# A change to a kernel

A Trainium2 kernel in raw Bass. Each change is traced through the code before it is run; then its result is given, and at the end why.

## The inputs

From the reference program:

~~~python
D_MODEL = 1024
BATCH = 1
SEQ = 512
DEPTH = 2
D_MIX = D_MODEL
D_CONV = D_MIX // 2
CONV_WIDTH = 31
CONV_PAD = CONV_WIDTH // 2
HEAD_DIM = 64
N_Q_HEADS = (D_MIX - D_CONV) // HEAD_DIM
N_KV_HEADS = 2
GQA_GROUP = N_Q_HEADS // N_KV_HEADS
D_ATTN = N_Q_HEADS * HEAD_DIM
D_KV = N_KV_HEADS * HEAD_DIM
D_IN = 2 * D_CONV + D_ATTN + 2 * D_KV
WINDOW = 128
BLOCK = 128
D_FF = 2816
EPS = 1e-6
kernel_name = "hybrid_conformer_conv_swa_alibi_macaron"
_drawn_inputs = setup_inputs
def setup_inputs(seed: int = 0) -> dict:
    key = jax.random.key(seed)
    ks = jax.random.split(key, 24)
    f32 = jnp.float32
    def nrm(k, shape, scale):
        return jax.random.normal(k, shape, f32) * scale
    def gain(k, shape):
        return 1.0 + 0.02 * jax.random.normal(k, shape, f32)
    return {
        "x": jax.random.normal(ks[0], (BATCH, SEQ, D_MODEL), f32),
        "ffn1_norm": gain(ks[1], (DEPTH, D_MODEL)),
        "ffn1_w_gate": nrm(ks[2], (DEPTH, D_MODEL, D_FF), D_MODEL ** -0.5),
        "ffn1_w_up": nrm(ks[3], (DEPTH, D_MODEL, D_FF), D_MODEL ** -0.5),
        "ffn1_w_down": nrm(ks[4], (DEPTH, D_FF, D_MODEL), D_FF ** -0.5),
        "mix_norm": gain(ks[5], (DEPTH, D_MODEL)),
        "w_in": nrm(ks[6], (DEPTH, D_MODEL, D_IN), D_MODEL ** -0.5),
        "conv_w": nrm(ks[7], (DEPTH, CONV_WIDTH, D_CONV), CONV_WIDTH ** -0.5),
        "conv_b": nrm(ks[8], (DEPTH, D_CONV), 0.01),
        "conv_ln_g": gain(ks[9], (DEPTH, D_CONV)),
        "conv_ln_b": nrm(ks[10], (DEPTH, D_CONV), 0.01),
        "attn_sink": nrm(ks[11], (DEPTH, N_Q_HEADS), 0.5),
        "out_norm_conv": gain(ks[12], (DEPTH, D_CONV)),
        "out_norm_attn": gain(ks[13], (DEPTH, D_ATTN)),
        "w_out": nrm(ks[14], (DEPTH, D_MIX, D_MODEL), D_MIX ** -0.5),
        "ffn2_norm": gain(ks[15], (DEPTH, D_MODEL)),
        "ffn2_w_gate": nrm(ks[16], (DEPTH, D_MODEL, D_FF), D_MODEL ** -0.5),
        "ffn2_w_up": nrm(ks[17], (DEPTH, D_MODEL, D_FF), D_MODEL ** -0.5),
        "ffn2_w_down": nrm(ks[18], (DEPTH, D_FF, D_MODEL), D_FF ** -0.5),
        "final_norm": gain(ks[19], (D_MODEL,)),
    }
def setup_inputs(seed=0):
    import zlib
    import numpy as np
    out = dict(_drawn_inputs(seed))
    spreads = {}
    factors = {'ffn1_norm': 4.496,
     'conv_b': 3.895,
     'conv_ln_g': 12.707,
     'conv_ln_b': 27.69,
     'out_norm_conv': 18.704,
     'out_norm_attn': 16.702,
     'ffn2_norm': 7.03,
     'final_norm': 8.002}
    for name, (base, spread) in spreads.items():
        noise = np.random.default_rng([zlib.crc32(name.encode()), seed]).standard_normal(out[name].shape)
        drawn = base * np.exp(spread * noise) if base else spread * noise
        out[name] = __import__('jax').numpy.asarray(drawn.astype(out[name].dtype))
    for name, factor in factors.items():
        out[name] = (out[name] * factor).astype(out[name].dtype)
    return out
~~~

## The kernel

This version passes the check below. Parts that the changes do not touch are left out, as marked.

~~~python
import math
from contextlib import ExitStack
import numpy as np
import concourse.bass as bass
from concourse import mybir
P = 128
D_MODEL, SEQ, DEPTH, D_FF = 1024, 512, 2, 2816
D_CONV, CONV_WIDTH, HEAD_DIM = 512, 31, 64
N_Q_HEADS, N_KV_HEADS = 8, 2
GROUP = N_Q_HEADS // N_KV_HEADS
CONV_PAD = CONV_WIDTH // 2
EPS = 1e-6
MASKED = 1e30
ND = D_MODEL // P
NF = D_FF // P
NC = D_CONV // P
NB = SEQ // P
RING = 4
LINE = 64
BANKS = 4
DOWN = (6, 6, 5, 5)
assert sum(DOWN) == NF
IN_TILES = ["g0", "a0", "g1", "a1", "g2", "a2", "g3", "a3", "k", "q0", "q1", "q2", "q3", "v"]
# ... lines 24 to 29 stand in the diff
FFN_TURNS, MIX_TURNS = 2 * NF, 24
LAYER_TURNS = 2 * FFN_TURNS + MIX_TURNS
OUT_A_TURN, OUT_C_TURN = 16, 24
SCALED = [t for t, name in enumerate(IN_TILES) if name[0] in "gkq"]
assert LAYER_SLOTS % RING == 0 and LAYER_TURNS % BANKS == 0
STATS = ["ffn1", "mix", "mean", "var", "attn", "conv", "ffn2"]
ROOTS = ["ffn1", "mix", "var", "attn", "conv", "ffn2"]
BY_TOKEN = ["var", "attn", "conv"]
G_MIX, G_FFN2, G_NEXT = 0, 8, 16
CONV_W = 24
CONV_B = CONV_W + NC * CONV_WIDTH
LN_G, LN_B, G_CONV, G_ATTN = CONV_B + 4, CONV_B + 8, CONV_B + 12, CONV_B + 16
SINK = CONV_B + 20
N_PAR = SINK + N_Q_HEADS
# ... lines 44 to 48 left out
def keys_of(b):
    first = max(0, b - 1)
# ... lines 51 to 56 left out
UNITS = [(g, c) for g in range(N_GROUPS) for c in range(GROUP)]
LEAD = 3 * GROUP
# ... lines 59 to 65 left out
def attention_turns():
    turns = [("scores", *unit) for unit in UNITS[:LEAD]]
# ... lines 68 to 95 left out
def encoder(nc, xT, first_gain, params, w_gu, w_down, w_in, w_out, out):
    with ExitStack() as ctx:
        def sb(name, shape, dt=F32, stack=ctx, align=32):
            return stack.enter_context(nc.sbuf_tensor(name, shape, dt, align_bytes=align))
        def sem(name):
            return ctx.enter_context(nc.semaphore(name))
        zero = sb("zero", [P, 1])
        std_token = sb("std_token", [P, NB])
        rstd_token = sb("rstd_token", [P, 2, NB])
        q_scale = sb("q_scale", [P, NC])
        eps = sb("eps", [P, 1])
        gain0 = sb("gain0", [P, ND])
        par = sb("par", [P, N_PAR])
# ... lines 109 to 117 left out
        xs_hi = sb("xs_hi", [P, ND, SEQ], F32R)
        xs_lo = sb("xs_lo", [P, ND, SEQ], F32R)
# ... lines 120 to 122 left out
        work = sb("work", [P, BANKS, SEQ])
        sq = sb("sq", [P, SEQ])
        sq_sum = sb("sq_sum", [P, SEQ])
        pool_taps = sb("pool_taps", [P, SEQ])
        std = sb("std", [P, SEQ])
        rstd = sb("rstd", [P, SEQ])
        dist = sb("dist", [P, 3 * P])
        ident = sb("ident", [P, P])
# ... lines 131 to 154 left out
        LN_BANK = [6, 3, 6, 2]
# ... lines 156 to 158 left out
        with ExitStack() as region:
            result = sb("result", [P, ND, SEQ], F32, region)
# ... lines 161 to 163 left out
        bank = [ctx.enter_context(nc.psum_tensor(f"bank{i}", [P, SEQ], F32)) for i in range(8)]
        side_bank = bank[7]
# ... lines 166 to 173 left out
        hi_made = sem("hi_made")
        split = sem("split")
        used = sem("used")
# ... lines 177 to 183 left out
        x_summed = sem("x_summed")
        x_kept = sem("x_kept")
        x_half = sem("x_half")
        x_hi_made = sem("x_hi_made")
        x_split = sem("x_split")
# ... lines 189 to 191 left out
        spread = sem("spread")
        rstd_copied = sem("rstd_copied")
        squared = sem("squared")
        sq_added = sem("sq_added")
# ... lines 196 to 200 left out
        small_made = sem("small_made")
# ... lines 202 to 229 left out
        y_hi_made = sem("y_hi_made")
        y_split = sem("y_split")
        y_squared = sem("y_squared")
        centred = sem("centred")
        ln_scaled = sem("ln_scaled")
# ... lines 235 to 240 stand in the diff
        def turn_no(l, n):
            return l * LAYER_TURNS + n
        def stat_no(l, name):
            return l * len(STATS) + STATS.index(name)
        def root_no(l, name):
            return l * len(ROOTS) + ROOTS.index(name)
        def spread_no(l, name):
            return l * len(BY_TOKEN) + BY_TOKEN.index(name)
        def scaled_no(l, t):
            return l * len(SCALED) + SCALED.index(t)
        def prep_no(l, which):
            return l * 3 + which
# ... lines 253 to 256 left out
        FFNS = [(0, 0, 0, 0, "ffn1"), (FFN_SLOTS + MIX_SLOTS, FFN_TURNS + MIX_TURNS, NF, 2, "ffn2")]
        MIX_S, MIX_T = FFN_SLOTS, FFN_TURNS
        stat_bank = {"ffn1": side_bank, "mix": side_bank, "ffn2": side_bank, "attn": side_bank, "mean": bank[3], "var": bank[2], "conv": bank[3]}
# ... lines 260 to 265 left out
        V_SLOT = BANKS - 1
        block = ctx.enter_context(nc.Block())
        @block.sync
        def _(sp):
            def load(l, n, r, src, width):
                sp.wait_ge(split, slot_no(l, n) + 1)
                sp.dma_start(stage[:, r, 0:width], src).then_inc(landed[r], 16)
            def ffn_loads(l, which, base):
                with sp.Fori(0, 2 * NF // RING) as i:
                    for j in range(RING):
                        src = w_gu[bass.ds(l, 1), which, bass.ds(i * RING + j, 1)]
                        load(l, base + i * RING + j, j, src.rearrange("o t p n -> p (o t n)"), 8 * P)
                if which == 0:
                    sp.wait_ge(x_split, prep_no(l, 0) * ND + ND)
                    sp.dma_start(par[:], params[bass.ds(l, 1)].rearrange("o p n -> p (o n)")).then_inc(par_landed, 16)
                with sp.Fori(0, ND) as m:
                    at = 0
                    for j, count in enumerate(DOWN):
                        src = w_down[bass.ds(l, 1), which, bass.ds(m, 1), :, at:at + count * P]
                        load(l, base + 2 * NF + m * 4 + j, j, src.rearrange("o t p n -> p (o t n)"), count * P)
                        at += count * P
            with sp.Fori(0, DEPTH) as l:
                ffn_loads(l, 0, 0)
                for s, (t, *half) in enumerate(IN_SLOTS):
                    width = 4 * P if half else 8 * P
                    start = 4 * P * half[0] if half else 0
                    src = w_in[bass.ds(l, 1), t, :, start:start + width].rearrange("o p n -> p (o n)")
                    load(l, MIX_S + s, s % RING, src, width)
                for s in range(8):
                    src = w_out[bass.ds(l, 1), s].rearrange("o p n -> p (o n)")
# ... lines 296 to 303 stand in the diff
        def _(pool):
            pool.sem_inc(split, 1)
            nc.gpsimd.iota(dist_int[:], pattern=[[-1, 3 * P]], base=P, channel_multiplier=1).then_inc(consts_p, 1)
            nc.gpsimd.memset(ident[:], 0.0).then_inc(consts_p, 1)
            pool.wait_ge(consts_p, 2)
            nc.gpsimd.affine_select(out=ident[:], in_=ident[:], compare_op=ALU.not_equal, fill=1.0, base=0,
                                    pattern=[[-1, P]], channel_multiplier=1).then_inc(consts_p, 1)
            pool.wait_ge(consts_v, 3)
            nc.gpsimd.affine_select(out=dist[:], in_=dist[:], compare_op=ALU.is_ge, fill=MASKED, base=0,
                                    pattern=[[1, 3 * P]], channel_multiplier=-1).then_inc(consts_p, 1)
            pool.wait_ge(consts_p, 4)
            nc.gpsimd.affine_select(out=dist[:], in_=dist[:], compare_op=ALU.is_ge, fill=MASKED, base=2 * P,
                                    pattern=[[-1, 3 * P]], channel_multiplier=1).then_inc(consts_p, 1)
            def low(l, n, r):
                pool.wait_ge(hi_made, slot_no(l, n) + 1)
                nc.gpsimd.tensor_tensor(w_lo[:, r, :], stage[:, r, :], w_hi[:, r, :].bitcast(F32),
                                        ALU.subtract).then_inc(split, 1)
            def add_square(prep, m, first=False, of=sq):
                pool.wait_ge(squared, prep * ND + m + 1)
                if not first:
                    pool.wait_ge(sq_added, prep * ND + m)
                start = zero[:, 0:1].to_broadcast([P, SEQ])
                nc.gpsimd.tensor_tensor(sq_sum[:], start if first else sq_sum[:], of[:],
                                        ALU.add).then_inc(sq_added, 1)
            def ffn_steps(l, base, next_prep, last):
                with pool.Fori(0, NF // 2) as i:
                    for j in range(4):
                        low(l, base + i * 4 + j + RING, j)
                at = base + 2 * NF
                for j in range(4):
                    low(l, at + RING + j, j)
                add_square(next_prep, 0, first=True)
                with pool.Fori(1, ND - 1) as m:
                    for j in range(4):
                        low(l, at + m * 4 + RING + j, j)
                    add_square(next_prep, m)
                if not last:
                    for j in range(4):
                        low(l, at + ND * 4 + j, j)
                    add_square(next_prep, ND - 1)
            pool.wait_ge(small_made, 1)
            pool.wait_ge(x_landed[2], 16)
            pool.sem_inc(split, RING - 1)
            with pool.Fori(0, DEPTH) as l:
# ... lines 348 to 364 left out
                def sink_args(b):
                    pool.wait_ge(scores_taken, l * N_UNITS + (b + 1) * 2 * GROUP)
                    nc.gpsimd.tensor_tensor(sink_arg[:, 2 * b:2 * b + 2, :].rearrange("p g c -> p (g c)"),
                                            neg_max[:, 2 * b:2 * b + 2, :].rearrange("p g c -> p (g c)"),
                                            par[:, SINK:SINK + N_Q_HEADS], ALU.add).then_inc(sink_ready, 1)
# ... lines 370 to 417 left out
                for s in range(4):
                    low(l, MIX_S + 16 + s + RING, s % RING)
                    for m in (2 * s, 2 * s + 1):
                        pool.wait_ge(evicted, turn_no(l, MIX_T + OUT_A_TURN + m) + 1 + BANKS)
                        nc.gpsimd.tensor_tensor(x[:, m, :], x[:, m, :], work[:, m % BANKS, :],
                                                ALU.add).then_inc(x_half, 1)
                for s in range(4):
                    for m in (2 * s, 2 * s + 1):
# ... lines 426 to 431 stand in the diff
                act.wait_ge(landed[r], uses * 16 + 16)
                act.wait_ge(used, slot_no(l, n) + 1)
                nc.scalar.activation(w_hi[:, r, :], stage[:, r, :], ACT.Copy).then_inc(hi_made, 1)
            def uses_of(l, n, r):
                return l * (LAYER_SLOTS // RING) + n
            def root(l, name, by_token=False):
                act.wait_ge(stat_made, stat_no(l, name) + 1)
                act.wait_ge(rstd_made, root_no(l, name) + 1)
                to, source = (std_token[:], stat_bank[name][:, 0:NB]) if by_token else (std[:], stat_bank[name][:])
                count = D_CONV if name in ("attn", "var", "conv") else D_MODEL
                nc.scalar.activation(to, source, ACT.Sqrt, bias=eps[:], scale=1.0 / count).then_inc(std_made, 1)
            def ffn_steps(l, base, turns, name, last):
                root(l, name)
                with act.Fori(0, NF // 2) as i:
                    for j in range(2):
                        f = i * 2 + j
                        high(l, base + f * 2 + RING, 2 * j, uses_of(l, base // RING + 1 + i, 0))
                        act.wait_ge(evicted, turn_no(l, turns + f * 2) + 1 + BANKS)
                        nc.scalar.activation(work[:, 2 * j, :], work[:, 2 * j, :], ACT.Silu).then_inc(silu_made, 1)
                        high(l, base + f * 2 + 1 + RING, 2 * j + 1, uses_of(l, base // RING + 1 + i, 0))
                at = base + 2 * NF
                def down(m):
                    for j in range(4):
                        high(l, at + m * 4 + RING + j, j, uses_of(l, at // RING + 1 + m, 0))
                with act.Fori(0, ND - 1) as m:
                    down(m)
                if not last:
                    down(ND - 1)
# ... lines 460 to 463 left out
            act.wait_ge(small_made, 1)
            nc.scalar.activation(std_token[:, 0:1], zero[:], ACT.Copy).then_inc(table_loaded, 1)
            act.wait_ge(gain_landed, 16)
            for m in range(ND):
                if m % 2 == 0:
                    act.wait_ge(x_landed[m // 2], 16)
                if m >= len(FIRST_BANKS):
                    act.wait_ge(x_split, m - len(FIRST_BANKS) + 1)
                nc.scalar.activation(gained_bank(m)[:], x[:, m, :], ACT.Copy,
                                     scale=gain0[:, m:m + 1]).then_inc(x_gained, 1)
                if m >= BY_VECTOR:
                    act.wait_ge(x_gained, m + 1)
                    nc.scalar.activation(xs_hi[:, m, :], gained_bank(m)[:], ACT.Copy).then_inc(x_high, 1)
                if m == 1:
                    high(0, 0, 0, 0)
                elif m == 5:
# ... lines 480 to 490 stand in the diff
                def tile_ready(t):
                    act.wait_ge(evicted, turn_no(l, MIX_T + t) + 1 + BANKS)
                def scaled_ready(t):
                    act.wait_ge(scaled, scaled_no(l, t) + 1)
                def gate_tanh(t):
                    scaled_ready(t)
                    nc.scalar.activation(in_bank(t)[:], in_bank(t)[:], ACT.Tanh, scale=0.5).then_inc(tanh_made, 1)
                def high_qk(t, hi):
                    scaled_ready(t)
                    nc.scalar.activation(hi, in_bank(t)[:], ACT.Copy).then_inc(qk_hi, 1)
                def high_k(t):
                    scaled_ready(t)
                    for kv in range(N_KV_HEADS):
                        rows = slice(HEAD_DIM * kv, HEAD_DIM * (kv + 1))
                        nc.scalar.activation(k_hi[rows, kv, :], in_bank(t)[rows, :], ACT.Copy).then_inc(qk_hi, 1)
# ... lines 506 to 517 left out
                def keep_factors(b):
# ... lines 519 to 521 left out
                    nc.scalar.activation(token_factors[:], att_bank("spread", b, 0)[:], ACT.Copy).then_inc(factors_kept, 1)
                def products(first, count):
                    for n in range(first, first + count):
# ... lines 525 to 530 left out
                        to = y_conv[:, c, :] if t == 0 else product[add % 3][:]
                        nc.scalar.activation(to, glu[:, c, V_TAPS + t:V_TAPS + t + SEQ], ACT.Copy,
                                             scale=par[:, at:at + 1]).then_inc(tap_product, 1)
                def keep_turned(g, c):
# ... lines 535 to 539 left out
                    nc.scalar.activation(pt[:, g % 2, 0:n, c, :], src, ACT.Copy).then_inc(pt_made, 1)
# ... lines 541 to 575 left out
                def high_attention(c, half):
                    at = slice(half * SEQ // 2, (half + 1) * SEQ // 2)
                    nc.scalar.activation(xs_hi[:, c, at], y_attn[:, c, at], ACT.Copy,
                                         scale=par[:, G_ATTN + c:G_ATTN + c + 1]).then_inc(y_hi_made, 1)
# ... lines 580 to 603 left out
                for c in range(NC):
                    nc.scalar.activation(squares[:, c, :], y_attn[:, c, :], ACT.Square).then_inc(y_squared, 1)
                def activate_channels(c):
                    to = bank[LN_BANK[c]][:]
# ... lines 608 to 610 left out
                    nc.scalar.activation(to, y_conv[:, c, :], ACT.Silu,
                                         bias=par[:, LN_B + c:LN_B + c + 1],
                                         scale=par[:, LN_G + c:LN_G + c + 1]).then_inc(ln_silu, 1)
                    act.wait_ge(ln_silu, l * NC + c + 1)
                    nc.scalar.activation(y_hi[:, c, :], to, ACT.Copy,
                                         scale=par[:, G_CONV + c:G_CONV + c + 1]).then_inc(y_hi_made, 1)
                def square_results(c):
                    nc.scalar.activation(glu[:, c, CONV_PAD:CONV_PAD + SEQ], bank[LN_BANK[c]][:],
                                         ACT.Square).then_inc(y_squared, 1)
# ... lines 620 to 628 left out
                for m in range(ND):
                    act.wait_ge(x_made, l * ND + m + 1)
                    new_x = in_bank(m)[:]
                    nc.scalar.activation(x[:, m, :], new_x, ACT.Copy).then_inc(x_copied, 1)
                    nc.scalar.activation(xs_hi[:, m, :], new_x, ACT.Copy,
                                         scale=par[:, G_FFN2 + m:G_FFN2 + m + 1]).then_inc(x_hi_made, 1)
                    act.wait_ge(sq_added, prep_no(l, 2) * ND + max(m - 1, 0))
                    act.wait_ge(x_copied, l * ND + m + 1)
                    nc.scalar.activation(x_square[m % 2][:], x[:, m, :], ACT.Square).then_inc(squared, 1)
# ... lines 638 to 644 stand in the diff
            dve.sem_inc(rstd_made, 1)
            nc.vector.memset(ones[:], 1.0).then_inc(consts_v, 1)
            dve.wait_ge(consts_p, 1)
            nc.vector.tensor_copy(dist[:], dist_int[:]).then_inc(consts_v, 1)
            dve.wait_ge(consts_v, 2)
            nc.vector.tensor_scalar(dist_neg[:], dist[:], -1.0, None, ALU.mult)
            nc.vector.memset(eps[:], EPS)
            nc.vector.memset(zero[:], 0.0)
# ... lines 653 to 656 left out
            dve.drain().then_inc(small_made, 1)
            dve.wait_ge(small_made, 1)
            nc.vector.tensor_tensor(dist[:], dist[:], dist_neg[:], ALU.max).then_inc(consts_v, 1)
            def split_x(prep, m, gain, gain_at):
                dve.wait_ge(x_hi_made, prep * ND + m + 1)
                nc.vector.scalar_tensor_tensor(chunk(xs_lo, m), chunk(x, m), column(gain, gain_at + m),
                                               chunk(xs_hi, m).bitcast(F32), ALU.mult,
                                               ALU.subtract).then_inc(x_split, 1)
            def recip(l, name):
                dve.wait_ge(std_made, root_no(l, name) + 1)
                nc.vector.reciprocal(rstd[:], std[:]).then_inc(rstd_made, 1)
            def rstd_ready(l, name):
                dve.wait_ge(rstd_made, root_no(l, name) + 2)
            def token_recip(l, name):
                dve.wait_ge(std_made, root_no(l, name) + 1)
                nc.vector.reciprocal(rstd_token[:, int(name != "var"), :], std_token[:]).then_inc(rstd_made, 1)
            def take_rstd(copy, spread_value, name):
                dve.wait_ge(spread, spread_value)
                nc.vector.tensor_copy(rstd[:], stat_bank[name][:]).then_inc(rstd_copied, 1)
                dve.wait_ge(rstd_copied, copy + 1)
            def tile_summed(l, slot):
                dve.wait_ge(used, slot_no(l, slot) + 1 + RING)
            def scale_tile(b, w, inc=1):
# ... lines 680 to 686 stand in the diff
                    for j in range(2):
                        f = i * 2 + j
                        h_no = l * 2 * NF + h_base + f
                        for part in (2 * j, 2 * j + 1):
                            tile_summed(l, base + i * 4 + part)
                            scale_tile(part, part)
                        own(l, turns + f * 2 + 1)
                        dve.wait_ge(silu_made, h_no + 1)
                        nc.vector.tensor_tensor(work[:, 2 * j + 1, :], work[:, 2 * j, :], work[:, 2 * j + 1, :],
                                                ALU.mult).then_inc(h_made, 1)
                        dve.wait_ge(h_made, h_no + 1)
                        nc.vector.tensor_scalar(chunk(h_hi, f), work[:, 2 * j + 1, :], 1.0, None,
                                                ALU.mult).then_inc(h_hi_made, 1)
                        dve.wait_ge(h_hi_made, h_no + 1)
                        nc.vector.tensor_tensor(chunk(h_lo, f), work[:, 2 * j + 1, :], chunk(h_hi, f).bitcast(F32),
                                                ALU.subtract).then_inc(h_split, 1)
                dve.wait_ge(par_landed, l * 16 + 16)
                for m in range(ND):
                    new_x, no = bank[m % BANKS][:], (2 * l + h_base // NF) * ND + m + 1
                    tile_summed(l, base + 2 * NF + m * 4 + 3)
# ... lines 707 to 713 stand in the diff
                    dve.wait_ge(sq_added, prep * ND + m)
                    nc.vector.tensor_tensor(sq[:], new_x, x[:, m, :], ALU.mult).then_inc(squared, 1)
                    dve.wait_ge(x_hi_made, prep * ND + m + 1)
                    nc.vector.scalar_tensor_tensor(xs_lo[:, m, :], new_x, par[:, gain_at + m:gain_at + m + 1],
                                                   xs_hi[:, m, :].bitcast(F32), ALU.mult,
                                                   ALU.subtract).then_inc(x_split, 1)
            def high_x(m, gain, gain_at):
                nc.vector.tensor_scalar(chunk(xs_hi, m), chunk(x, m), column(gain, gain_at + m), None,
                                        ALU.mult).then_inc(x_hi_made, 1)
            for m in range(ND):
                if m < BY_VECTOR:
                    dve.wait_ge(x_gained, m + 1)
                    nc.vector.tensor_copy(xs_hi[:, m, :], gained_bank(m)[:]).then_inc(x_hi_made, 1)
# ... lines 727 to 729 left out
                nc.vector.tensor_tensor(xs_lo[:, m, :], gained_bank(m)[:], xs_hi[:, m, :].bitcast(F32),
                                        ALU.subtract).then_inc(x_split, 1)
            dve.sem_inc(x_hi_made, ND - BY_VECTOR)
            for m in range(1, ND - 1):
                dve.wait_ge(squared, m + 1)
                if m > 1:
# ... lines 736 to 742 stand in the diff
                def in_summed(t):
                    tile_summed(l, MIX_S + (t if t < 12 else 13 + 2 * (t - 12)))
                def out_summed(slot, m):
                    if m % 2:
                        tile_summed(l, MIX_S + slot + m // 2)
                    else:
                        dve.wait_ge(half_used, l * ND + (slot - 16) + m // 2 + 1)
                def own_tile(t):
                    own(l, turn(t))
                def scale_in_place(t):
                    in_summed(t)
                    to = in_bank(t)[:]
                    if IN_TILES[t][0] == "q":
                        c = int(IN_TILES[t][1])
                        nc.vector.scalar_tensor_tensor(to, to, q_scale[:, c:c + 1], rstd[:], ALU.mult,
                                                       ALU.mult).then_inc(scaled, 1)
                    else:
                        nc.vector.tensor_tensor(to, to, rstd[:], ALU.mult).then_inc(scaled, 1)
                def open_gate(t):
                    dve.wait_ge(tanh_made, l * NC + t // 2 + 1)
                    nc.vector.scalar_tensor_tensor(gate_scale[:], in_bank(t)[:], 1.0, rstd[:], ALU.add,
                                                   ALU.mult).then_inc(evicted, 1)
                def gated(t):
                    in_summed(t)
                    own_tile(t - 1)
                    nc.vector.scalar_tensor_tensor(glu[:, t // 2, CONV_PAD:CONV_PAD + SEQ], in_bank(t)[:], 0.5,
                                                   gate_scale[:], ALU.mult, ALU.mult).then_inc(evicted, 1)
# ... lines 770 to 779 left out
                def taps(first, count):
                    for n in range(first, first + count):
                        c, t = V_ORDER[n]
                        to = conv_bank[c % 2][:]
# ... lines 784 to 792 left out
                        else:
                            dve.wait_ge(tapped, l * NC * V_TAPS + V_NO[c, t - 1] + 1)
                            nc.vector.scalar_tensor_tensor(to, h, w, to, ALU.mult, ALU.add).then_inc(tapped, 1)
# ... lines 796 to 800 left out
                def bias_scores(g, c, first_tap=0, n_taps=0):
                    b, kv = divmod(g, 2)
                    first, n = keys_of(b)
# ... lines 804 to 921 left out
                def out_a(m):
                    if m >= BANKS:
                        dve.wait_ge(x_half, l * ND + m - BANKS + 1)
                    out_summed(16, m)
                    nc.vector.tensor_tensor(work[:, m % BANKS, :], in_bank(m)[:], rstd[:],
                                            ALU.mult).then_inc(evicted, 1)
                def scale_channels(c):
                    dve.wait_ge(y_squared, l * 3 * NC + c + 1)
                    nc.vector.tensor_tensor(y_conv[:, c, :], y_conv[:, c, :], stat_bank["var"][:],
                                            ALU.mult).then_inc(ln_scaled, 1)
# ... lines 932 to 943 left out
                dve.wait_ge(spread, spread_no(l, "var") + 1)
# ... lines 945 to 965 left out
                own(l, turn(OUT_A_TURN + ND - 1))
                token_recip(l, "conv")
                take_rstd(2 * l + 1, spread_no(l, "conv") + 1, "conv")
                def split_new_x(m):
                    dve.wait_ge(x_hi_made, prep_no(l, 2) * ND + m + 1)
                    nc.vector.scalar_tensor_tensor(xs_lo[:, m, :], in_bank(m)[:], par[:, G_FFN2 + m:G_FFN2 + m + 1],
                                                   xs_hi[:, m, :].bitcast(F32), ALU.mult,
                                                   ALU.subtract).then_inc(x_split, 1)
                for m in range(ND):
                    out_summed(20, m)
                    nc.vector.tensor_tensor(in_bank(m)[:], in_bank(m)[:], rstd[:], ALU.mult).then_inc(out_scaled, 1)
                    dve.wait_ge(x_half, l * ND + m + 1)
                    dve.wait_ge(out_scaled, l * ND + m + 1)
                    nc.vector.tensor_tensor(in_bank(m)[:], in_bank(m)[:], x[:, m, :], ALU.add).then_inc(x_made, 1)
# ... lines 980 to 989 stand in the diff
        def _(pe):
            pe.sem_inc(used, RING)
            def triple(to, wh, wl, mh, ml, first, last):
                nc.tensor.matmul(to, wh, mh, start=first, stop=False)
                nc.tensor.matmul(to, wh, ml, start=False, stop=False)
                return nc.tensor.matmul(to, wl, mh, start=False, stop=last)
            def weights(r, i):
                at = slice(i * P, (i + 1) * P)
                return w_hi[:, r, at], w_lo[:, r, at]
            def take(l, n):
                pe.wait_ge(split, slot_no(l, n) + 1 + RING)
            def open_bank(l, turn):
                pe.wait_ge(evicted, turn_no(l, turn) + 1)
            def statistic(name, of):
                nc.tensor.matmul(stat_bank[name][:], ones[:], of, start=True, stop=True).then_inc(stat_made, 1)
            def x_statistic(l, name):
                pe.wait_ge(sq_added, l * 3 * ND + {"ffn1": ND, "mix": 2 * ND, "ffn2": 3 * ND}[name])
                statistic(name, sq_sum[:])
            def sum_tokens(to, of):
                for b in range(NB):
                    last = nc.tensor.matmul(to[:, b:b + 1], of[:, b * P:(b + 1) * P], ones[:, 0:1],
                                            start=True, stop=True)
                last.then_inc(stat_made, 1)
            def spread_factors(l, name):
                pe.wait_ge(rstd_made, root_no(l, name) + 2)
                to, factors = stat_bank[name], rstd_token[:, int(name != "var"), :]
                for b in range(NB):
                    last = nc.tensor.matmul(to[:, b * P:(b + 1) * P], factors[:, b:b + 1].to_broadcast([P, P]),
                                            ident[:], start=True, stop=True)
                last.then_inc(spread, 1)
            def model_tile(l, n, r, turn, b, prep=None, part=(0, ND), between=None):
                first, end = part
                take(l, n)
                if first == 0:
                    open_bank(l, turn)
                    if prep is not None:
                        pe.wait_ge(x_split, prep * ND + BANKS + 1)
                for k in range(first, end):
                    if prep is not None:
                        pe.wait_ge(x_split, prep * ND + k + 1)
                    last = triple(bank[b][:], *weights(r, k - first), xs_hi[:, k, :], xs_lo[:, k, :], k == 0,
                                  k == ND - 1)
                    if k == end - 1:
# ... lines 1033 to 1057 stand in the diff
                for m in range(ND):
# ... lines 1059 to 1065 stand in the diff
                        pe.wait_ge(h_split, l * 2 * NF + h_base + f + count)
                        for k in range(count):
                            last = triple(bank[m % BANKS][:], *weights(n, k), h_hi[:, f, :], h_lo[:, f, :], f == 0,
                                          f == NF - 1)
                            f += 1
                        last.then_inc(used, 1)
            pe.wait_ge(consts_v, 1)
            pe.wait_ge(consts_p, 3)
            for l in range(DEPTH):
                ffn_steps(l, 0, 0, 0, prep_no(l, 0), "ffn1", prep_no(l, 1))
                def in_tile(t, between=None):
                    model_tile(l, MIX_S + t, t % RING, MIX_T + t, IN_BANKS[t % BANKS], prep_no(l, 1) if t == 0 else None,
                               between=between)
                def half_tile(t, half):
                    s = 12 + 2 * (t - 12) + half
                    model_tile(l, MIX_S + s, s % RING, MIX_T + t, IN_BANKS[t % BANKS], part=(4 * half, 4 * half + 4))
                def tile_taken(t):
                    pe.wait_ge(evicted, turn_no(l, MIX_T + t) + 1 + BANKS)
# ... lines 1084 to 1092 left out
                def scores(g, c):
                    b, kv = divmod(g, 2)
                    first, n = keys_of(b)
                    k = ATT["scores", g, c]
                    q, keys = slice(b * P, (b + 1) * P), slice(first * P, (first + n) * P)
                    to = att_bank("scores", g, c)[:, 0:n * P]
# ... lines 1099 to 1104 left out
                def turn_weights(g, c):
# ... lines 1106 to 1109 left out
                    for i in range(n):
                        last = nc.tensor.transpose(att_bank("turned", g, c)[:, i * P:(i + 1) * P],
                                                   probs[g % PROBS][:, c, i * P:(i + 1) * P], ident[:])
                    last.then_inc(turned, 1)
                def weigh_values(g):
                    b, kv = divmod(g, 2)
                    first, n = keys_of(b)
# ... lines 1117 to 1119 left out
                    for i in range(n):
                        last = nc.tensor.matmul(side_bank[:], v[:, first + i, kv, :],
# ... lines 1122 to 1124 left out
                def spread_denominators(b):
                    pe.wait_ge(r_widened, (l * NB + b + 1) * N_KV_HEADS)
                    bank_taken(ATT["spread", b, 0])
                    for c in range(GROUP):
                        last = nc.tensor.matmul(att_bank("spread", b, 0)[:, c * P:(c + 1) * P],
# ... lines 1130 to 1132 left out
                def out_tile(first_slot, m, hi, lo, done, between):
                    s = first_slot + m // 2
                    for c in range(NC):
                        if m == 0:
                            pe.wait_ge(y_split, l * 3 * NC + done + c + 1)
                        last = triple(in_bank(m)[:], *weights(s % RING, 4 * (m % 2) + c),
# ... lines 1139 to 1143 left out
                def attention_tiles(between):
                    take(l, MIX_S + 16)
                    for half in range(2):
                        at = slice(half * SEQ // 2, (half + 1) * SEQ // 2)
                        for m in range(2):
                            if half == 0:
                                open_bank(l, MIX_T + OUT_A_TURN + m)
                            for c in range(NC):
                                if m == 0:
                                    pe.wait_ge(y_split, l * 3 * NC + half * NC + c + 1)
                                last = triple(in_bank(m)[:, at], *weights(16 % RING, 4 * m + c),
# ... lines 1155 to 1204 left out
                for b in range(NB):
                    last = nc.tensor.transpose(side_bank[:, b * P:(b + 1) * P], work[:, V_SLOT, b * P:(b + 1) * P],
                                               ident[:])
                last.then_inc(v_turned, 1)
# ... lines 1209 to 1223 left out
                attention_tiles({(2, 1): attention_statistic, (3, 0): lambda: spread_factors(l, "attn")})
                channel_tiles({(0, 1): conv_statistic, (1, 2): lambda: spread_factors(l, "conv")})
                pe.wait_ge(x_split, prep_no(l, 2) * ND + ND - 2)
                ffn_steps(l, FFN_SLOTS + MIX_SLOTS, FFN_TURNS + MIX_TURNS, NF, prep_no(l, 2), "ffn2", prep_no(l, 3))
            for of in (sq_sum, sq):
# ... lines 1229 to 1239 stand in the diff
def tiles_of(w, n_out):
    *lead, k, n = w.shape
    w = w.reshape(*lead, k // P, P, n // n_out, n_out)
    d = len(lead)
    w = w.transpose(*range(d), d + 2, d + 1, d, d + 3)
    return w.reshape(*lead, n // n_out, P, k // P * n_out)
def heads_paired(v, axis):
# ... lines 1247 to 1249 left out
def kernel(**inputs):
# ... lines 1251 to 1254 left out
    conv_w = a["conv_w"].transpose(0, 2, 1).reshape(DEPTH, NC, P, CONV_WIDTH).transpose(0, 2, 1, 3)
    params = np.concatenate([
        by_partition(a["mix_norm"]), by_partition(a["ffn2_norm"]), by_partition(next_norm),
        conv_w.reshape(DEPTH, P, NC * CONV_WIDTH), by_partition(a["conv_b"]), by_partition(a["conv_ln_g"]),
# ... lines 1259 to 1263 left out
        both = np.stack([tiles_of(a[f"{ffn}_w_gate"], P), tiles_of(a[f"{ffn}_w_up"], P)], axis=2)
# ... lines 1265 to 1292 left out
~~~

## The check

Each version is built for the chip and then run in the instruction-level simulator with its race detector on. The run must end, and the outputs must be finite and agree with the reference within bounds. A version can fail by a data race, a semaphore race, a deadlock, NaN or inf, wrong values, a read of memory that it has not written, or a refusal by the build. The simulator fills memory that was never written with NaN and refuses most reads of bytes that still belong to an earlier tile.

## Change 1, to the kernel above

~~~diff
--- before.py
+++ after.py
@@ -24,6 +24,9 @@
 IN_SLOTS = [(t,) for t in range(12)] + [(12, 0), (12, 1), (13, 0), (13, 1)]
 IN_BANKS = [0, 1, 4, 5]
 FIRST_BANKS = [4, 5, 6, 7, 1, 2, 3]
+ZERO_AHEAD, ZERO_BETWEEN = 16, 2
+ZERO_SQUARE, ZERO_ROOT = 3, 1
+BY_POOL = 2
 BY_VECTOR = 6
 FFN_SLOTS, MIX_SLOTS = 2 * NF + 4 * ND, 24
 LAYER_SLOTS = 2 * FFN_SLOTS + MIX_SLOTS
@@ -235,6 +238,10 @@
         ln_silu = sem("ln_silu")
         neg_sink_made = sem("neg_sink_made")
         result_v = sem("result_v")
+        result_p = sem("result_p")
+        x_weighted = sem("x_weighted")
+        root_ready = sem("root_ready")
+        factors_copied = sem("factors_copied")
         stored = sem("stored")
         def slot_no(l, n):
             return l * LAYER_SLOTS + n
@@ -296,8 +303,11 @@
                     load(l, MIX_S + 16 + s, s % RING, src, 8 * P)
                 ffn_loads(l, 1, FFN_SLOTS + MIX_SLOTS)
             out_v = out.rearrange("(k p) n -> p k n", p=P)
-            for m in range(ND):
-                sp.wait_ge(result_v, m + 1)
+            for m in (2, 3, 4, 0, 5, 6, 1, 7):
+                if m < BY_POOL:
+                    sp.wait_ge(result_p, m + 1)
+                else:
+                    sp.wait_ge(result_v, m - BY_POOL + 1)
                 sp.dma_start(out_v[:, m, :], result[:, m, :]).then_inc(stored, 16)
             sp.wait_ge(stored, 16 * ND)
         @block.gpsimd
@@ -426,6 +436,10 @@
                         add_square(prep_no(l, 2), m, first=m == 0, of=x_square[m % 2])
                     low(l, MIX_S + 20 + s + RING, s % RING)
                 ffn_steps(l, FFN_SLOTS + MIX_SLOTS, prep_no(l, 3), last=True)
+            pool.wait_ge(x_weighted, BY_POOL)
+            pool.wait_ge(factors_copied, 1)
+            for m in range(BY_POOL):
+                nc.gpsimd.tensor_tensor(result[:, m, :], work[:, m, :], std[:], ALU.mult).then_inc(result_p, 1)
         @block.scalar
         def _(act):
             def high(l, n, r, uses):
@@ -480,11 +494,13 @@
                     high(0, 1, 1, 0)
             for l in range(DEPTH):
                 for j in range(0 if l else 2, RING):
-                    high(l, j, j, uses_of(l, 0, 0))
+                    if l or j < RING - 1:
+                        high(l, j, j, uses_of(l, 0, 0))
                 if l == 0:
                     for m in range(ND):
                         to = x_squares[:, m, :] if m < ND - 1 else sq[:]
                         nc.scalar.activation(to, x[:, m, :], ACT.Square).then_inc(squared, 1)
+                    high(0, RING - 1, RING - 1, 0)
                 ffn_steps(l, 0, 0, "ffn1", last=False)
                 def mix_high(s):
                     high(l, MIX_S + s + RING, s % RING, uses_of(l, (MIX_S + s) // RING + 1, 0))
@@ -638,7 +654,19 @@
                     if m % 2:
                         mix_high(20 + m // 2)
                 ffn_steps(l, FFN_SLOTS + MIX_SLOTS, FFN_TURNS + MIX_TURNS, "ffn2", last=True)
+            summed = (DEPTH * 2 - 1) * ND
+            for m in range(BY_POOL):
+                act.wait_ge(x_kept, summed + m + 1)
+                nc.scalar.activation(work[:, m, :], x[:, m, :], ACT.Copy,
+                                     scale=par[:, G_NEXT + m:G_NEXT + m + 1]).then_inc(x_weighted, 1)
+            nc.scalar.activation(std[:, 0:1], eps[:], ACT.Sqrt).then_inc(root_ready, 1)
+            act.wait_ge(x_summed, summed + ND)
+            act.wait_ge(sq_added, (DEPTH * 3 + 1) * ND - 1)
+            nc.scalar.activation(sq[:], bank[(ND - 1) % BANKS][:], ACT.Square).then_inc(squared, 1)
             root(DEPTH, "ffn1", by_token=True)
+            act.wait_ge(spread, spread_no(DEPTH, "var") + 1)
+            act.wait_ge(root_ready, 1)
+            nc.scalar.activation(std[:], side_bank[:], ACT.Copy).then_inc(factors_copied, 1)
         @block.vector
         def _(dve):
             dve.sem_inc(evicted, BANKS)
@@ -680,7 +708,7 @@
                 nc.vector.tensor_tensor(work[:, w, :], bank[b][:], rstd[:], ALU.mult).then_inc(evicted, inc)
             def own(l, turn):
                 dve.wait_ge(evicted, turn_no(l, turn) + 1 + BANKS)
-            def ffn_steps(l, base, turns, h_base, prep, name, gain_at):
+            def ffn_steps(l, base, turns, h_base, prep, name, gain_at, last=False):
                 recip(l, name)
                 with dve.Fori(0, NF // 2) as i:
                     rstd_ready(l, name)
@@ -707,7 +735,15 @@
                     nc.vector.scalar_tensor_tensor(new_x, new_x, 0.5, x[:, m, :], ALU.mult,
                                                    ALU.add).then_inc(x_summed, 1)
                     dve.wait_ge(x_summed, no)
+                    if last and m == ND - 1:
+                        dve.wait_ge(squared, prep * ND + ND)
                     nc.vector.tensor_copy(x[:, m, :], new_x).then_inc(x_kept, 1)
+                    if last:
+                        if m < ND - 1:
+                            dve.wait_ge(x_kept, no)
+                            dve.wait_ge(sq_added, prep * ND + m)
+                            nc.vector.tensor_tensor(sq[:], new_x, x[:, m, :], ALU.mult).then_inc(squared, 1)
+                        continue
                     nc.vector.tensor_scalar(xs_hi[:, m, :], new_x, par[:, gain_at + m:gain_at + m + 1], None,
                                             ALU.mult).then_inc(x_hi_made, 1)
                     dve.wait_ge(x_kept, no)
@@ -736,7 +772,7 @@
                     dve.wait_ge(sq_added, m)
                 nc.vector.tensor_tensor(sq_sum[:], x_squares[:, 0, :] if m == 1 else sq_sum[:], x_squares[:, m, :],
                                         ALU.add).then_inc(sq_added, 2 if m == 1 else 1)
-            with dve.Fori(0, DEPTH) as l:
+            for l in range(DEPTH):
                 ffn_steps(l, 0, 0, 0, prep_no(l, 1), "ffn1", G_MIX)
                 def turn(t):
                     return MIX_T + t
@@ -980,10 +1016,12 @@
                     if m:
                         split_new_x(m - 1)
                 split_new_x(ND - 1)
-                ffn_steps(l, FFN_SLOTS + MIX_SLOTS, FFN_TURNS + MIX_TURNS, NF, prep_no(l, 3), "ffn2", G_NEXT)
+                ffn_steps(l, FFN_SLOTS + MIX_SLOTS, FFN_TURNS + MIX_TURNS, NF, prep_no(l, 3), "ffn2", G_NEXT,
+                          last=l == DEPTH - 1)
             token_recip(DEPTH, "ffn1")
+            dve.wait_ge(x_kept, DEPTH * 2 * ND)
             dve.wait_ge(spread, spread_no(DEPTH, "var") + 1)
-            for m in range(ND):
+            for m in range(BY_POOL, ND):
                 nc.vector.scalar_tensor_tensor(result[:, m, :], x[:, m, :], par[:, G_NEXT + m:G_NEXT + m + 1],
                                                side_bank[:], ALU.mult, ALU.mult).then_inc(result_v, 1)
         @block.tensor
@@ -1033,25 +1071,42 @@
                         last.then_inc(used, 1)
                     if between and k in between:
                         between[k]()
-            def first_tile(turn):
+            def add_zeros(to, count, start):
+                for n in range(count):
+                    nc.tensor.matmul(to[:, 0:P], zero[:].to_broadcast([P, P]), ident[:], start=start, stop=start)
+            def first_tiles(turn):
+                def high_part(j, k):
+                    wh = weights(j, k)[0]
+                    nc.tensor.matmul(bank[j][:], wh, xs_hi[:, k, :], start=k == 0, stop=False)
+                    nc.tensor.matmul(bank[j][:], wh, xs_lo[:, k, :], start=False, stop=False)
                 open_bank(0, turn)
+                pe.wait_ge(small_made, 1)
+                add_zeros(bank[0], ZERO_AHEAD, True)
                 pe.wait_ge(hi_made, 1)
                 for k in range(ND):
-                    wh = weights(0, k)[0]
                     pe.wait_ge(x_split, k + 1)
-                    nc.tensor.matmul(bank[0][:], wh, xs_hi[:, k, :], start=k == 0, stop=False)
-                    nc.tensor.matmul(bank[0][:], wh, xs_lo[:, k, :], start=False, stop=False)
-                take(0, 0)
-                for k in range(ND):
-                    last = nc.tensor.matmul(bank[0][:], weights(0, k)[1], xs_hi[:, k, :], start=False, stop=k == ND - 1)
-                last.then_inc(used, 1)
+                    high_part(0, k)
+                    if k < ND // 2:
+                        add_zeros(bank[0], ZERO_BETWEEN, False)
+                    if k == ND // 2:
+                        open_bank(0, turn + 1)
+                        pe.wait_ge(hi_made, 2)
+                    if k >= ND // 2:
+                        high_part(1, 2 * k - ND)
+                        high_part(1, 2 * k - ND + 1)
+                for j in range(2):
+                    take(0, j)
+                    for k in range(ND):
+                        last = nc.tensor.matmul(bank[j][:], weights(j, k)[1], xs_hi[:, k, :], start=False,
+                                                stop=k == ND - 1)
+                    last.then_inc(used, 1)
             def ffn_steps(l, base, turns, h_base, prep, name, next_prep):
                 first = l == 0 and name == "ffn1"
                 if first:
-                    first_tile(turns)
-                for j in range(int(first), 4):
+                    first_tiles(turns)
+                for j in range(2 * int(first), 4):
                     model_tile(l, base + j, j, turns + j, j, prep if j == 0 else None,
-                               between={3: lambda: x_statistic(l, name)} if j == 2 else None)
+                               between={6 if first else 3: lambda: x_statistic(l, name)} if j == 2 else None)
                 with pe.Fori(1, NF // 2) as i:
                     for j in range(4):
                         model_tile(l, base + i * 4 + j, j, turns + i * 4 + j, j)
@@ -1059,7 +1114,8 @@
                     if m < BANKS:
                         open_bank(l, turns + 2 * NF + m)
                     else:
-                        pe.wait_ge(x_split, next_prep * ND + m - BANKS + 1)
+                        bank_left = squared if l == DEPTH - 1 and name == "ffn2" else x_split
+                        pe.wait_ge(bank_left, next_prep * ND + m - BANKS + 1)
                     f = 0
                     for n, count in enumerate(DOWN):
                         take(l, base + 2 * NF + m * 4 + n)
@@ -1229,11 +1285,13 @@
                 if of is sq_sum:
                     pe.wait_ge(sq_added, (DEPTH * 3 + 1) * ND - 1)
                 else:
+                    add_zeros(bank[0], ZERO_SQUARE, True)
                     pe.wait_ge(squared, (DEPTH * 3 + 1) * ND)
                 for b in range(NB):
                     last = nc.tensor.matmul(side_bank[:, b:b + 1], of[:, b * P:(b + 1) * P], ones[:, 0:1],
                                             start=of is sq_sum and b == 0, stop=of is sq and b == NB - 1)
             last.then_inc(stat_made, 1)
+            add_zeros(bank[0], ZERO_ROOT, True)
             spread_factors(DEPTH, "ffn1")
 def by_partition(v):
     return v.reshape(v.shape[0], -1, P).transpose(0, 2, 1)
~~~

### Trace

1. Hunks in order.
- Constants: zero-matmul counts and `BY_POOL = 2`.
- Semaphores `result_p`, `x_weighted`, `root_ready`, `factors_copied`.
- Sync: stores reordered; chunks 0 and 1 wait on `result_p`.
- Pool tail: `result[:, 0:2]` from `work` and `std`.
- Scalar prologue: `high(0, 3, 3, 0)` moves behind the squares.
- Scalar tail: writes `work[:, 0:2]`, `std[:, 0:1]`, `sq` (from `bank[3]`), then `std` from `side_bank`.
- Vector `ffn_steps(last)`: no `xs_hi`, `xs_lo`, `x_hi_made`, `x_split` in the last ffn2, and no square for m = 7.
- Vector layer loop unrolled.
- Vector tail: waits on `x_kept`, chunks 2 to 7 only.
- Tensor `first_tiles`: banks 0 and 1, zero matmuls, statistic moved to k = 6.
- Tensor down loop: waits on `squared` in the last ffn2.
- Tensor tail: zero matmuls into `bank[0]`.

2. Does `first_tiles` write `bank[1]` while the prologue still uses it? `FIRST_BANKS = [4, 5, 6, 7, 1, 2, 3]` omits bank 0 and suggests chunk 4 sits in bank 1; the definition of `gained_bank` is left out. The first write, `high_part(1, 0)`, comes at k = 4 after `pe.wait_ge(x_split, 5)`. The fifth `x_split` increment is on vector's subtract for m = 4, the last read of that bank, itself behind `x_hi_made` or `x_high`. Chunk 7 reuses the bank of chunk 0. Operand order: k = 4 reads chunks 0, 1; k = 5 reads 2, 3; k = 7 reads 6, 7 after `x_split >= 8`. `hi_made >= 2` covers `w_hi` slot 1, made at m == 5. No chunk is read early.

3. Accumulation in `bank[0]`. The 16 leading zero matmuls each open and close a group; `high_part(0, 0)` with `start=True` then overwrites all 512 columns. The in-between ones have `start=False` and add zero onto columns 0:128 whose bits are set, which is the accumulate case in the Trainium skill, PSUM — Partial Sum Buffer. Bank 1's `start` clears only bank 1's bits. `zero` is covered by `small_made`, `ident` by `consts_p >= 3`. A broadcast fp32 stationary operand with fp32 `ident` gives a 128-column fp32 PSUM output, within one bank. The sums are unchanged.

4. Does moving `high(0, 3, 3, 0)` deadlock? It needs `landed[3]` and `used >= 4`, which `pe.sem_inc(used, RING)` supplies. `hi_made` order stays 0, 1, 2, 3. The statistic in tile 2 at k = 6 needs `sq_added >= 8`, and the squares are now issued earlier on scalar, before slot 3. No cycle forms.

5. Counts in the last ffn2, prep = 6, `summed` = 24. `squared` is 48 on entry; vector adds 49 to 55 for m = 0 to 6; scalar adds 56. Pool with `last=True` adds squares m = 0 to 6, so `sq_added` ends at 55. Scalar waits `x_summed >= 32` and `sq_added >= 55`, writes `sq`, and vector at m = 7 waits `squared >= 56` before copying `bank[3]`. So the two PSUM readers of bank 3 are serialized, and scalar's write of `sq` follows pool's last read. Tensor waits `squared >= 56`, matching `(DEPTH * 3 + 1) * ND`. Increment 56 cannot overtake 55, since `sq_added >= 55` implies it.

6. Bank reuse in the last down loop. m = 4 waits `squared >= 49`: vector's square for m = 0, which reads bank 0 after `x_kept >= no`, so the copy out is also done. m = 7 waits 52, the square for m = 3, bank 3. The old `x_split` waits go, with their increments; sync's `x_split` wait is only for `which == 0`, value 8 or 32, still reached.

7. Tail zeros into `bank[0]`. Bank 0 last held m = 4. Tensor has just waited `sq_added >= 55`, which follows `squared >= 55`, later than vector's square for m = 4 (53) and its copy. These writes touch only bank 0, so the open group in `side_bank` (bank 7) keeps its bits.

8. Scalar's writes to `work[:, 0:2]`. The wait is `x_kept >= 25, 26`, the copies for m = 0, 1 (`no` = 24 + m + 1). Among the earlier users of `work`, vector's `h_lo` subtracts come last. Tile m = 0 waits on `h_split` for all 22 chunks before `used`, which vector waits on before `x_summed` and `x_kept`. The chain orders them. `par` was landed for layer 1 long before.

9. The `std[:, 0:1]` write. Prior reader: `recip(1, "ffn2")`, observed through `rstd_ready` and the `x_kept` chain; prior writer `root(1, "ffn2")` is upstream of that. The later full write waits `root_ready >= 1`. Pool reads `std` after `factors_copied >= 1` and `work` after `x_weighted >= 2`. Pool's writes to `result` come after everything in the layers through `spread`. Store waits: `result_v` 1 to 6 for m = 2 to 7, `result_p` 1, 2. All match.

10. Who touches `side_bank` after `spread_factors(DEPTH, "ffn1")`? Before the change only vector did. Now scalar has `act.wait_ge(spread, spread_no(DEPTH, "var") + 1)` (value 7) followed by `activation(std[:], side_bank[:], ACT.Copy)`, and vector has `dve.wait_ge(spread, spread_no(DEPTH, "var") + 1)` followed by six `scalar_tensor_tensor` reads of `side_bank[:]`. Is either ordered behind the other? Vector's waits are `std_made` (in `token_recip`, from the earlier root), `x_kept >= 32` and `spread >= 7`. `factors_copied` is waited on by pool alone. Scalar waits on nothing from `result_v`. Both engines are released by the same increment and read the whole of bank 7, all four quadrants. The Trainium skill, PSUM — Partial Sum Buffer, states that two different engines on one bank and quadrant at once raise the collision error, scalar read against vector read included, and colliding readers mostly get wrong data. The author's added wait in step 5 guards exactly such a pair on bank 3; none exists here. The question does not close.

11. Remaining places. Unrolling vector's loop leaves the semaphore values as plain integers with the same formulas. `dve.wait_ge(x_kept, 32)` closes the same-engine read of `x[:, 7]`. Four semaphores are added; the full list is left out, so no total is formed. No new memory is allocated.

12. Weighing. Counts, accumulation flags and bank reuse in steps 2 to 9 close on printed waits, and no deadlock appears. The one open fault is step 10: scalar's copy and vector's multiplies read bank 7 with no order between them on every schedule. The remaining doubt is whether a read against a read is reported; the check lists PSUM bank conflicts among races, so the forecast is a data race on `side_bank` at the tail.

Verdict before the run: it fails with a data race (chance of passing: 22 in 100).

### Result

The version failed with a data race.

~~~text
PsumBankConflict: PSUM bank conflict (core 0): Activation READ(bank7) and the earlier DVE READ(bank7) both use PSUM bank 7, partitions 0-31, and nothing orders them: the earlier instruction is DVE instruction #1150 and engine Activation is only synchronized with DVE instructions through #1144.
Prior Instruction I-4490 : DVE TensorScalarPtr out=[dt.float32@result_set+3584:[[4096, 128], [1, 512]]] in=[dt.float32@x_set+3584:[[4096, 128], [1, 512]], dt.float32@par_set+23:[[176, 128], [1, 1]], dt.float32@bank7_set:[[512, 128], [1, 512]]] op0=AluOpType.mult reverse0=False op1=AluOpType.mult reverse1=False apply_transpose=False is_tensor_scalar_addr=False is_scalar_tensor_tensor=True is_tensor_tensor_scan=False negate_second_output=False  update:S[result_v]++1
Current Instruction I-2708 : ACT Activation wait:S[root_ready]>=1 out=[dt.float32@std_set:[[512, 128], [1, 512]]] in=[dt.float32@bank7_set:[[512, 128], [1, 512]], 0, 1, 0] func=ActivationFunctionType.Copy  update:S[factors_copied]++1
~~~

## Trying a fix

Step 10 found this fault: Activation I-2708 is scalar's copy of bank 7 into `std`; DVE I-4490 is the m = 7 multiply, #1150. Both follow `spread`, while Activation is synchronized only through #1144. Vector must wait for `factors_copied`, which pool alone awaits now.

~~~diff
--- before.py
+++ after.py
@@ -1022,4 +1022,5 @@
             dve.wait_ge(x_kept, DEPTH * 2 * ND)
             dve.wait_ge(spread, spread_no(DEPTH, "var") + 1)
+            dve.wait_ge(factors_copied, 1)
             for m in range(BY_POOL, ND):
                 nc.vector.scalar_tensor_tensor(result[:, m, :], x[:, m, :], par[:, G_NEXT + m:G_NEXT + m + 1],
~~~

The single increment of `factors_copied` is attached to scalar's copy, so all six vector reads of bank 7 now follow it. That copy needs `spread`, `root_ready` and scalar's earlier work, none of which waits on `result_v`, so no cycle forms. No memory or semaphore is added. The bank 3 pair is already ordered by `squared`. What remains is a second fault behind the first one, such as one in the left-out lines or a rounding change. Chance of passing: 90 in 100.

The patched version passed the check.

The run confirms that the wait orders the two readers of `side_bank`; the patched version was not run on a chip. The patch cures the fault and gives up the overlap of scalar's copy with vector's multiplies. "Vector must wait for `factors_copied`" is too strong: scalar could instead wait for `result_v` to reach `ND - BY_POOL` = 6 before its copy, which would hold back pool's two chunks.

## Why change 1 failed

The Trainium skill, PSUM — Partial Sum Buffer, gives the rule: two engines may not use one bank and quadrant at once, reads against reads included. In the original kernel scalar's tail read of bank 7, `root(DEPTH, "ffn1", by_token=True)`, preceded vector's reads through `std_made`.

A chip would be harmed too (not run): by that page, overlapping reads raise the collision error and mostly return wrong data.

The trace in hindsight. Step 10 decided it. One clause of step 12 is false: the check as printed names a data race and a semaphore race and does not list PSUM bank conflicts among them. Its clause that steps 2 to 9 close on printed waits is too strong for step 2, as told below. The result settles the doubt of step 12: a read against a read in one PSUM bank is reported. Step 2 rested on the left-out `gained_bank` for chunks 4 and 7, and on left-out waits before vector's subtract; the patched version passed with those lines unchanged. Step 11 formed no semaphore total; the version was built and ran, so the count was accepted.

To carry over. When a change gives a PSUM bank a second reader on another engine, check that the two readers are ordered wherever they use the same quadrant, by a wait of one on the other or by a chain of waits through other engines, or give each reader its own bank. A shared wait on the producer's semaphore releases both and does not order one behind the other.
